# Rework of the neighbourhood-attention probability and value path, the V projection's PSUM accumulation, the opening loads and the tail of the gate schedule

A Trainium2 kernel in Tile, reviewed for correctness before it was run.

## The reference

~~~python
import math
import jax, jax.numpy as jnp
from jax import lax
import numpy as np
D_MODEL = 1024
BATCH = 1
SEQ = 512
DEPTH = 2
PLE_DIM = 256
GRID_W = 64
EPS = 1e-6
ROPE_THETA = 10000.0
HA = 4
DH_A = 64
DV_A = 2 * DH_A
WIDTH_A = HA * DV_A
QBLK = 128
CB = 512
CONV_W = 31
HC = 8
DC = 64
WIDTH_C = HC * DC
NA_KR = 8
NA_KC = 16
D_FF = int(math.ceil(8 * D_MODEL / 3 / 256) * 256)
COLS = [
    HA * 2 * DH_A,
    HA * 2 * DH_A,
    WIDTH_A,
    2 * CB,
    WIDTH_C,
    WIDTH_C,
    WIDTH_C,
    3 * D_MODEL,
]
SPLITS = list(np.cumsum(COLS)[:-1].tolist())
D_IN = int(sum(COLS))
kernel_name = "hybrid_diffattn_conformer_natten_block"
def rmsnorm(x, g):
    x32 = x.astype(jnp.float32)
    y = x32 * lax.rsqrt(jnp.mean(x32 * x32, axis=-1, keepdims=True) + EPS)
    return (y * g.astype(jnp.float32)).astype(x.dtype)
def layernorm(x, g, b):
    x32 = x.astype(jnp.float32)
    mu = jnp.mean(x32, axis=-1, keepdims=True)
    var = jnp.mean(jnp.square(x32 - mu), axis=-1, keepdims=True)
    y = (x32 - mu) * lax.rsqrt(var + EPS)
    return (y * g.astype(jnp.float32) + b.astype(jnp.float32)).astype(x.dtype)
def rope_tables(seq, dim):
    inv = 1.0 / (ROPE_THETA ** (jnp.arange(0, dim, 2, dtype=jnp.float32) / dim))
    ang = jnp.arange(seq, dtype=jnp.float32)[:, None] * inv[None, :]
    ang = jnp.concatenate([ang, ang], axis=-1)
    return jnp.cos(ang), jnp.sin(ang)
def apply_rope(x, cos, sin):
    half = x.shape[-1] // 2
    x1, x2 = x[..., :half], x[..., half:]
    rot = jnp.concatenate([-x2, x1], axis=-1)
    return (x.astype(jnp.float32) * cos + rot.astype(jnp.float32) * sin).astype(x.dtype)
def diff_attention(qa, ka, va, lq1, lk1, lq2, lk2, subln_g, lam_init, cos, sin):
    B, S, _ = qa.shape
    q = qa.reshape(B, S, HA, 2, DH_A).transpose(0, 2, 3, 1, 4)
    k = ka.reshape(B, S, HA, 2, DH_A).transpose(0, 2, 3, 1, 4)
    v = va.reshape(B, S, HA, DV_A).transpose(0, 2, 1, 3)
    q = apply_rope(q, cos, sin)
    k = apply_rope(k, cos, sin)
    f32 = jnp.float32
    lam = (jnp.exp(jnp.sum(lq1.astype(f32) * lk1.astype(f32)))
           - jnp.exp(jnp.sum(lq2.astype(f32) * lk2.astype(f32))) + lam_init)
    scale = DH_A ** -0.5
    nb = S // QBLK
    qb = q.reshape(B, HA, 2, nb, QBLK, DH_A).transpose(3, 0, 1, 2, 4, 5)
    def block(qi):
        s = jnp.einsum('bhcqd,bhckd->bhcqk', qi, k).astype(f32) * scale
        a = jax.nn.softmax(s, axis=-1)
        a = (a[:, :, 0] - lam * a[:, :, 1]).astype(v.dtype)
        return jnp.einsum('bhqk,bhkd->bhqd', a, v)
    o = lax.map(block, qb)
    o = o.transpose(1, 2, 0, 3, 4).reshape(B, HA, S, DV_A)
    o = rmsnorm(o, subln_g) * (1.0 - lam_init)
    return o.transpose(0, 2, 1, 3).reshape(B, S, WIDTH_A)
def conformer_conv(u, conv_w, conv_b, cln_g, cln_b):
    a, g = jnp.split(u, 2, axis=-1)
    z = a * jax.nn.sigmoid(g)
    z = lax.conv_general_dilated(
        z, conv_w.astype(z.dtype), window_strides=(1,),
        padding=[(CONV_W // 2, CONV_W // 2)],
        dimension_numbers=('NWC', 'WIO', 'NWC'),
        feature_group_count=CB)
    z = z + conv_b
    z = layernorm(z, cln_g, cln_b)
    return jax.nn.silu(z)
def neighbourhood_attention(qc, kc, vc, rpb):
    B, S, _ = qc.shape
    R = S // GRID_W
    KR = min(NA_KR, R)
    q = qc.reshape(B, R, GRID_W, HC, DC).transpose(1, 0, 3, 2, 4)
    k = kc.reshape(B, R, GRID_W, HC, DC).transpose(0, 3, 1, 2, 4)
    v = vc.reshape(B, R, GRID_W, HC, DC).transpose(0, 3, 1, 2, 4)
    cols = jnp.arange(GRID_W)
    cs = jnp.clip(cols - NA_KC // 2, 0, GRID_W - NA_KC)
    col_idx = cs[:, None] + jnp.arange(NA_KC)[None, :]
    col_off = col_idx - cols[:, None] + (NA_KC - 1)
    scale = DC ** -0.5
    def row(args):
        q_r, r = args
        rstart = jnp.clip(r - KR // 2, 0, R - KR)
        kr = lax.dynamic_slice_in_dim(k, rstart, KR, axis=2)
        vr = lax.dynamic_slice_in_dim(v, rstart, KR, axis=2)
        kn = kr[:, :, :, col_idx]
        vn = vr[:, :, :, col_idx]
        s = jnp.einsum('bhwd,bhrwcd->bhwrc', q_r, kn).astype(jnp.float32) * scale
        row_off = rstart + jnp.arange(KR) - r + (NA_KR - 1)
        bias = rpb[:, row_off[:, None, None], col_off[None, :, :]]
        s = s + bias.transpose(0, 2, 1, 3)[None].astype(jnp.float32)
        a = jax.nn.softmax(s.reshape(B, HC, GRID_W, KR * NA_KC), axis=-1)
        a = a.reshape(B, HC, GRID_W, KR, NA_KC).astype(vn.dtype)
        return jnp.einsum('bhwrc,bhrwcd->bhwd', a, vn)
    o = lax.map(row, (q, jnp.arange(R)))
    return o.transpose(1, 0, 3, 2, 4).reshape(B, S, WIDTH_C)
def setup_inputs(seed: int = 0) -> dict:
    key = jax.random.key(seed)
    ks = iter(jax.random.split(key, 32))
    L, D = DEPTH, D_MODEL
    def nrm(shape, scale):
        return jax.random.normal(next(ks), shape, jnp.float32) * scale
    def gain(shape):
        return 1.0 + nrm(shape, 0.02)
    return {
        "x": nrm((BATCH, SEQ, D), 1.0),
        "p": nrm((DEPTH, BATCH, SEQ, PLE_DIM), 1.0),
        "norm_mix": gain((L, D)),
        "w_in": nrm((L, D, D_IN), D ** -0.5),
        "lam_q1": nrm((L, DH_A), 0.1),
        "lam_k1": nrm((L, DH_A), 0.1),
        "lam_q2": nrm((L, DH_A), 0.1),
        "lam_k2": nrm((L, DH_A), 0.1),
        "subln_g": gain((L, DV_A)),
        "conv_w": nrm((L, CONV_W, 1, CB), CONV_W ** -0.5),
        "conv_b": nrm((L, CB), 0.02),
        "cln_g": gain((L, CB)),
        "cln_b": nrm((L, CB), 0.02),
        "rpb": nrm((L, HC, 2 * NA_KR - 1, 2 * NA_KC - 1), 0.02),
        "w_br_a": nrm((L, WIDTH_A, D), WIDTH_A ** -0.5),
        "w_br_b": nrm((L, CB, D), CB ** -0.5),
        "w_br_c": nrm((L, WIDTH_C, D), WIDTH_C ** -0.5),
        "w_o": nrm((L, D, D), D ** -0.5),
        "norm_ffn": gain((L, D)),
        "w_ffn_gate": nrm((L, D, D_FF), D ** -0.5),
        "w_ffn_up": nrm((L, D, D_FF), D ** -0.5),
        "w_ffn_down": nrm((L, D_FF, D), D_FF ** -0.5),
        "norm_ple": gain((L, D)),
        "w_ple_in": nrm((L, PLE_DIM, D), PLE_DIM ** -0.5),
        "w_ple_gate": nrm((L, D, D), D ** -0.5),
        "norm_final": gain((D,)),
    }
def reference(x, p, norm_mix, w_in, lam_q1, lam_k1, lam_q2, lam_k2, subln_g,
              conv_w, conv_b, cln_g, cln_b, rpb, w_br_a, w_br_b, w_br_c, w_o,
              norm_ffn, w_ffn_gate, w_ffn_up, w_ffn_down, norm_ple, w_ple_in,
              w_ple_gate, norm_final):
    S = x.shape[1]
    cos, sin = rope_tables(S, DH_A)
    for i in range(DEPTH):
        lam_init = 0.8 - 0.6 * math.exp(-0.3 * i)
        h = rmsnorm(x, norm_mix[i])
        proj = h @ w_in[i]
        qa, ka, va, glu_in, qc, kc, vc, gates = jnp.split(proj, SPLITS, axis=-1)
        ya = diff_attention(qa, ka, va, lam_q1[i], lam_k1[i], lam_q2[i], lam_k2[i],
                            subln_g[i], lam_init, cos, sin)
        yb = conformer_conv(glu_in, conv_w[i], conv_b[i], cln_g[i], cln_b[i])
        yc = neighbourhood_attention(qc, kc, vc, rpb[i])
        ga, gb, gc = jnp.split(jax.nn.sigmoid(gates), 3, axis=-1)
        merged = (ga * (ya @ w_br_a[i]) + gb * (yb @ w_br_b[i])
                  + gc * (yc @ w_br_c[i]))
        x = x + merged @ w_o[i]
        h = rmsnorm(x, norm_ffn[i])
        x = x + (jax.nn.silu(h @ w_ffn_gate[i]) * (h @ w_ffn_up[i])) @ w_ffn_down[i]
        h = rmsnorm(x, norm_ple[i])
        x = x + jax.nn.sigmoid(h @ w_ple_gate[i]) * (p[i] @ w_ple_in[i])
    return rmsnorm(x, norm_final)
_drawn_inputs = setup_inputs
def setup_inputs(seed=0):
    import zlib
    import numpy as np
    out = dict(_drawn_inputs(seed))
    spreads = {}
    factors = {'norm_mix': 2.743,
     'subln_g': 5.781,
     'conv_b': 3.297,
     'cln_g': 5.805,
     'cln_b': 6.187,
     'rpb': 8.0,
     'norm_ffn': 3.454,
     'norm_ple': 8.0,
     'norm_final': 2.804}
    for name, (base, spread) in spreads.items():
        noise = np.random.default_rng([zlib.crc32(name.encode()), seed]).standard_normal(out[name].shape)
        drawn = base * np.exp(spread * noise) if base else spread * noise
        out[name] = __import__('jax').numpy.asarray(drawn.astype(out[name].dtype))
    for name, factor in factors.items():
        out[name] = (out[name] * factor).astype(out[name].dtype)
    return out
~~~

## The kernel before

This version passed the check below.

Parts that the change does not touch are left out, as marked.

~~~python
import math
import numpy as np
import concourse.bass as bass
import concourse.bacc as bacc
import concourse.tile as tile
from concourse import mybir
from concourse.bass_utils import run_bass_kernel_spmd
from concourse.masks import make_identity
F32 = mybir.dt.float32
F32R = mybir.dt.float32r
I32 = mybir.dt.int32
AF = mybir.ActivationFunctionType
ALU = mybir.AluOpType
AX = mybir.AxisListType
PSUM = bass.MemoryType.PSUM
DRAM = bass.MemoryType.DRAM
P = 128
L = 2
S = 512
GW = 64
GR = 8
D = 1024
KD = 8
HA = 4
HC = 8
CB = 512
CONV_W = 31
HALO = CONV_W // 2
NA_KR = 8
NA_KC = 16
NW = 256
KEY0 = (0, 64, 192, 256)
PLE = 256
DFF = 2816
NFB = DFF // P
HB = NFB // 2
EPS = 1e-6
OFF_QA, OFF_KA, OFF_VA, OFF_GLU = 0, 512, 1024, 1536
OFF_QC, OFF_KC, OFF_VC, OFF_G = 2560, 3072, 3584, 4096
FILL = -1.0e30
PAR_L = 8 + 8 + 8 + 1 + 4 + 4 + 4 + 4 * CONV_W
PAR = L * PAR_L + 8
WARM = 10
BG = dict(glu=4, natten=3, diff=1, gatec=2, branchc=1, gateb=4, mergea=3, mergea2=2)
GAP = 144
BACC = dict(dynamic_dma_scratch_size=1024)
def lam_init(i):
    return 0.8 - 0.6 * math.exp(-0.3 * i)
class Net:
# ... lines 50 to 76 left out
    def tick(self):
# ... lines 78 to 81 left out
        if self.queue and max(self.free, self.queue[0][0]) <= self.now:
# ... lines 83 to 86 left out
            self.phase = old
    def later(self, gen, delay, gap):
        self.queue.append((self.now + delay, gen, self.phase, gap))
    def drain(self, e):
        while e in self.live:
            self.step(e)
# ... lines 93 to 104 left out
    def sb(self, tag, shape, dt=F32, bufs=None):
        return self.pool.tile(shape, dt, name=self.nm(tag), tag=tag, bufs=bufs or self.bufs[tag])
    def parts_of(self, tag, shape, n, dt=F32):
        t = self.sb(tag, [P, n, *shape], dt)
        return [t[:, k] for k in range(n)]
    def ps(self, tag, shape=(P, 512), dt=F32):
        return self.psum.tile(list(shape), dt, name=self.nm(tag), tag=tag, bufs=self.pbufs[tag])
    def act(self, out, in_, func, table=None, **kw):
        i = self.nc.scalar.activation(out, in_, func, **kw)
        if table is not None:
            if table != self.act_set:
                self.act_prev, self.act_now, self.act_set = self.act_now, [], table
            for q in self.act_prev:
                self.tc.add_manual_dep(
# ... lines 119 to 126 left out
    def stt(self, out, a, s, b, op0, op1):
        return self.nc.vector.scalar_tensor_tensor(out, a, s, b, op0, op1)
    def split(self, hi, lo, src):
        self.act(hi, src, AF.Copy)
        self.tt(lo, src, hi.bitcast(F32), ALU.subtract)
    def weights(self, ap, n):
# ... lines 133 to 138 left out
        return hi, lo
    def mm3(self, out, wh, wl, ah, al, first, last):
        mm = self.nc.tensor.matmul
        mm(out, wh, ah, start=first, stop=False)
        mm(out, wh, al, start=False, stop=False)
        mm(out, wl, ah, start=False, stop=last)
    def gemm(self, out, ap, acts, first=True, last=True):
        n = len(acts)
        for o in range(0, n, 8):
            c = min(8, n - o)
            wh, wl = self.weights(ap[:, o * P:(o + c) * P], c * P)
            for k in range(c):
# ... lines 151 to 155 left out
                self.chunk()
    def norm(self, sq, n, waits, done, spread=True, eps=None):
        nc = self.nc
        yield waits[0]
        st = self.ps("tr", (P, 4, P))
        for c in range(4):
# ... lines 162 to 170 left out
        nc.gpsimd.tensor_tensor(col, ms, self.power, ALU.pow)
        yield waits[1]
        bc = self.ps("tr", (P, 4, P))
        for c in range(4):
# ... lines 175 to 184 left out
    def main_norm(self, sq, waits=(2, 2)):
        self.col = self.rb = None
        self.run(self.norm(sq, D, waits, self.rows))
    def spread(self, bc):
        r = self.sb("r", [P, 512])
        self.act(r, bc, AF.Copy)
        return r
    def operand(self, x, g, h):
        if isinstance(h, str):
            h = self.sb(h, [P, 2, 512], F32R)
        self.act(h[:, 0, :], x, AF.Copy, scale=g)
        self.stt(h[:, 1, :], x, g, h[:, 0, :].bitcast(F32), ALU.mult, ALU.subtract)
        return h
    def norm_chunk(self, k, x, g, tag, st):
        if k == KD - 1:
            self.sumsq(k, x, st)
        h = self.operand(x, g, tag)
        if k < KD - 1:
            self.sumsq(k, x, st)
        return h
    def sumsq(self, k, x, st):
        if k == 0:
            st.append(self.sb("ss", [P, 512]))
            self.act(st[0], x, AF.Square)
        else:
            q = self.sb("t", [P, 512])
            self.act(q, x, AF.Square)
            self.tt(st[0], st[0], q, ALU.add)
    def build(self):
        nc, tc, a = self.nc, self.tc, self.a
        self.bufs = dict(wr=2, wh=3, wl=3, h=8, qk=2, kh=2, v=4, pt=2, y=5, z=5, x=4, t=8, rp=4,
                         e=4, a=3, r=4, ss=1, sm=8, rc=4, b=4, s=8)
        self.bg, self.w_ahead = BG, 400
        self.pbufs = dict(mm=3, sc=2, tr=2, av=1)
        with tc.tile_pool(name="sb", bufs=1) as self.pool, \
                tc.tile_pool(name="ps", bufs=1, space=PSUM) as self.psum, \
                tc.tile_pool(name="dr", bufs=1, space=DRAM) as dram:
            xs = dram.tile([KD, P, 512], F32, name="xs")
            with tc.manual_schedule(engines={mybir.EngineType.PE}):
                h = self.opening()
                xsrc = a["xT"]
                for i in range(L):
                    h = self.layer(i, h, xsrc, xs)
                    xsrc = xs
    def opening(self):
        nc, a = self.nc, self.a
        self.parts = self.sb("par", [P, PAR], bufs=1)
        self.small()
        nc.scalar.dma_start(self.parts, a["par"])
        xc = [t for _ in range(KD // 2) for t in self.parts_of("x", [512], 2)]
        for k in range(2):
            nc.scalar.dma_start(xc[k], a["xT"][k])
        self.consts()
        warm = self.ps("av")
        for _ in range(WARM):
            nc.tensor.matmul(warm, self.zero_r, self.zero_r[:, None, :].to_broadcast([P, 4, P]),
                             start=True, stop=True)
        blocks = []
        lows = [t for _ in range(2) for t in self.parts_of("qk", [1024], 2, F32R)]
        raws = {"t": [self.sb("t", [P, 256]) for _ in range(4)],
                "rp": [self.sb("rp", [P, 256]) for _ in range(4)],
                "e": [self.sb("e", [P, 512]) for _ in range(4)]}
        for m in range(4):
            src = a["w_in"][0, (OFF_GLU + (0 if m % 2 else CB)) // P + m // 2]
            blocks.append((src, self.sb("y", [P, 1024], F32R), lows[m],
                           self.ps("sc" if m == 3 else "mm")))
        self.first = [b[3] for b in blocks]
        h, st = [], []
        self.phase = "glu"
        for k in range(KD):
            if k > 1:
                nc.sync.dma_start(xc[k], a["xT"][k])
            pieces = {0: (0, 256, "t"), 2: (256, 512, "rp"), 4: (512, 1024, "e")}
            if k == 0:
                h.append(self.operand(xc[k], self.par(0, "mix", k), "h"))
            if k in pieces:
                c0, c1, tag = pieces[k]
                for m, (src, wh, wl, _) in enumerate(blocks):
                    raw = raws[tag][m]
                    nc.sync.dma_start(raw, src[:, c0:c1])
                    self.split(wh[:, c0:c1], wl[:, c0:c1], raw)
            if k:
                h.append(self.operand(xc[k], self.par(0, "mix", k), "h"))
            s = slice(k * P, k * P + P)
            for src, wh, wl, ps in blocks:
                self.mm3(ps, wh[:, s], wl[:, s], h[k][:, 0, :], h[k][:, 1, :],
                         k == 0, k == KD - 1)
            if k:
                self.sumsq(k - 1, xc[k - 1], st)
            if k == KD - 1:
                self.sumsq(k, xc[k], st)
                self.main_norm(st[0], (1, 1))
            self.tick()
        self.p0 = self.tc.cur_priority
        return h
    def small(self):
        for tag in ("ident", "ones"):
            self.sb(tag, [P, P], bufs=1)
        for tag in ("onesr", "zeror"):
            self.sb(tag, [P, P], F32R, bufs=1)
        for tag, n in (("b", NW), ("s", 10), ("sm", 8), ("rc", 4)):
            self.sb(tag, [P, n])
        for tag, n in (("lam", 2 * L), ("nlam", L), ("subg", L), ("power", 4)):
            self.sb(tag, [P, n], bufs=1)
        self.sb("gap", [P, GAP], bufs=1)
    def par(self, i, name, k=0):
        off = {"mix": 0, "ffn": 8, "ple": 16, "sub": 24, "cb": 25, "lg": 29, "lb": 33, "cw": 37}
        c = L * PAR_L + k if name == "fin" else i * PAR_L + off[name] + k
        return self.parts[:, c:c + 1]
    def consts(self):
        nc, a = self.nc, self.a
        self.ident = self.sb("ident", [P, P], bufs=1)
        make_identity(nc, self.ident)
        self.power = self.sb("power", [P, 4], bufs=1)
        nc.vector.memset(self.power, -0.5)
        self.ones = self.sb("ones", [P, P], bufs=1)
        nc.vector.memset(self.ones, 1.0)
        self.act(self.sb("rc", [P, 1]), self.ones[:, 0:1], AF.Sigmoid, table="sigmoid")
        self.ones_r = self.sb("onesr", [P, P], F32R, bufs=1)
        nc.vector.tensor_copy(self.ones_r, self.ones)
        self.zero_r = self.sb("zeror", [P, P], F32R, bufs=1)
        nc.vector.tensor_scalar(self.zero_r, self.ones, 0.0, None, ALU.mult)
    def lambdas(self):
        nc, a = self.nc, self.a
        lv = self.sb("t", [P, 2, 2 * L * 64])
        nc.sync.dma_start(lv, a["lam"])
        pr = self.sb("t", [P, 2 * L, 64])
        self.tt(pr, lv[:, 0, :].rearrange("p (a b) -> p a b", b=64),
                lv[:, 1, :].rearrange("p (a b) -> p a b", b=64), ALU.mult)
        ls = self.sb("lam", [P, 2 * L], bufs=1)
        nc.vector.tensor_reduce(out=ls, in_=pr, op=ALU.add, axis=AX.X)
        self.act(ls, ls, AF.Exp, table="exp")
        self.nlam = self.sb("nlam", [P, L], bufs=1)
        self.tt(self.nlam, ls[:, 0:L], ls[:, L:2 * L], ALU.subtract)
        self.subg = self.sb("subg", [P, L], bufs=1)
        for i in range(L):
            v = self.nlam[:, i:i + 1]
            nc.vector.tensor_scalar(v, v, lam_init(i), -1.0, ALU.add, ALU.mult)
            nc.vector.tensor_scalar(self.subg[:, i:i + 1], self.par(i, "sub"),
                                    1.0 - lam_init(i), None, ALU.mult)
    def layer(self, i, h, xsrc, xs):
        self.i, self.h = i, h
        zs, cs = [], []
        self.todo = self.taps(zs, cs)
        self.glu(zs)
        if i == 0:
            self.lambdas()
        yc, ya, yb = [], [], []
        sn, sd = {}, {}
        self.natten_in(0, sn, yc)
# ... lines 335 to 338 left out
        self.natten_in(3, sn, yc)
        acc, gb = [], []
        self.diff_in(0, sd, ya)
        self.diff_v(0, sd)
        self.diff_in(1, sd, ya)
        self.gate_c(acc, 0)
        self.diff_in(2, sd, ya)
        self.diff_v(1, sd)
        self.diff_in(3, sd, ya)
        for m in range(1, KD):
            self.gate_c(acc, m)
        for m in range(2):
            self.gate_b(gb, m)
        for g in acc + gb:
            self.act(g, g, AF.Sigmoid, table="sigmoid")
        self.branch_c(acc, yc)
        for m in range(2, KD):
            self.gate_b(gb, m)
            self.act(gb[m], gb[m], AF.Sigmoid, table="sigmoid")
        self.merge_a(ya, acc, cs, yb)
        mg = self.merge_b(yb, acc, gb)
        x, h = self.w_o(mg, xsrc)
        pairs = self.inputs()
        h = self.ffn(h, x)
        return self.ple(h, x, xs, pairs)
    def proj(self, col0, tag="mm"):
        if self.first:
            return self.first.pop(0)
        ps = self.ps(tag)
        self.gemm(ps, self.a["w_in"][self.i, col0 // P], self.h)
        return ps
    def glu(self, zs):
        self.phase = "glu"
        nc = self.nc
        for j in range(4):
            sg, ta = self.sb("t", [P, 512]), self.sb("t", [P, 512])
            z = self.sb("z", [P, GW + 2 * HALO, GR])
            zs.append(z)
            pg = self.proj(OFF_GLU + CB + j * P, "sc" if self.i == 0 and j == 2 else "mm")
            def gate(pg=pg, sg=sg):
                self.tt(sg, pg, self.rb, ALU.mult)
                self.act(sg, sg, AF.Sigmoid, table="sigmoid")
            self.ready(gate)
            pa = self.proj(OFF_GLU + j * P)
            def value(j=j, pa=pa, sg=sg, ta=ta, z=z):
                self.tt(ta, pa, self.rb, ALU.mult)
                mid = z[:, HALO:HALO + GW, :]
                zc = self.tt(mid.rearrange("p a b -> p (a b)"), ta, sg, ALU.mult)
                nc.vector.memset(z[:, 0:HALO, 0:1], 0.0)
                nc.vector.memset(z[:, HALO + GW:, GR - 1:GR], 0.0)
                nc.vector.tensor_copy(z[:, 0:HALO, 1:GR], z[:, GW:GW + HALO, 0:GR - 1])
                nc.vector.tensor_copy(z[:, HALO + GW:, 0:GR - 1], z[:, HALO:2 * HALO, 1:GR])
                if j:
                    self.background(zc, self.bg["glu"])
            self.ready(value)
    def taps(self, zs, cs):
        for j, z in enumerate(zs):
            zf = z.rearrange("p a b -> p (a b)")
            c = self.sb("z", [P, 512])
            cs.append(c)
            for d in range(CONV_W):
                w = self.par(self.i, "cw", j * CONV_W + d)
                src = zf[:, d * GR:d * GR + 512]
                if d == 0:
                    yield self.nc.vector.tensor_scalar(c, src, w, self.par(self.i, "cb", j),
                                                       ALU.mult, ALU.add)
                else:
                    yield self.stt(c, src, w, c, ALU.mult, ALU.add)
    def background(self, after, n):
        ph, self.phase = self.phase, "conv"
        for _ in range(n):
            i = next(self.todo, None)
            if i is not None:
                self.tc.add_manual_dep(
                    i.ins, after.ins.name,
                    mybir.DependencyInfo(mybir.DependencyClass.NoSync, mybir.DependencyReason.DATA),
                    reason="background")
        self.phase = ph
    def conv(self, cs, ys):
        self.phase = "conv"
        nc, i = self.nc, self.i
        for _ in self.todo:
            pass
        sm = self.sb("ss", [P, 512])
        self.tt(sm, cs[0], cs[1], ALU.add)
        self.tt(sm, sm, cs[2], ALU.add)
        self.tt(sm, sm, cs[3], ALU.add)
        yield 2
        mu = self.ps("tr")
        nc.tensor.matmul(mu, self.ones, sm, start=True, stop=True)
        st = []
        for j, c in enumerate(cs):
            self.stt(c, mu, -1.0 / CB, c, ALU.mult, ALU.add)
            self.sumsq(j, c, st)
        def done(col, rb):
            for j, c in enumerate(cs):
                self.tt(c, c, rb, ALU.mult)
                sg = self.sb("t", [P, 512])
                self.act(sg, c, AF.Sigmoid, table="sigmoid",
                         scale=self.par(i, "lg", j), bias=self.par(i, "lb", j))
                self.nc.vector.tensor_scalar(c, c, self.par(i, "lg", j), self.par(i, "lb", j),
                                             ALU.mult, ALU.add)
                if j % 2 == 0:
                    two = self.parts_of("qk", [2, 512], 2, F32R)
                y = two[j % 2]
                self.tt(c, c, sg, ALU.mult)
                self.split(y[:, 0, :], y[:, 1, :], c)
                ys.append(y)
        yield from self.norm(st[0], CB, (3, 2), done)
    def values(self, ap):
        mm = self.nc.tensor.matmul
        accs = [self.ps("mm", (P, 2, 256)) for _ in range(2)]
        for acc in accs:
            mm(acc.rearrange("p a b -> p (a b)"), self.zero_r,
               self.ones_r[:, None, :].to_broadcast([P, 4, P]), start=True, stop=False)
        for o in range(0, KD, 4):
            wh, wl = self.weights(ap[:, o * 256:(o + 4) * 256], 1024)
            for k in range(o, o + 4):
                s = slice((k - o) * 256, (k - o + 1) * 256)
                for t in range(4):
                    out = accs[t // 2][:, t % 2, :]
                    ts = slice(t * P, (t + 1) * P)
                    mm(out, self.h[k][:, 0, ts], wh[:, s], start=False, stop=False)
                    mm(out, self.h[k][:, 0, ts], wl[:, s], start=False, stop=False)
                    mm(out, self.h[k][:, 1, ts], wh[:, s], start=False,
                       stop=k == KD - 1 and t % 2 == 1)
                self.chunk()
                self.chunk()
        vs = []
        for acc in accs:
            u = len(vs)
            v = self.sb("v", [P, 2, 2, 256], F32R)
            for t in range(2):
                r = self.col[:, 2 * u + t:2 * u + t + 1]
                self.act(v[:, t, 0, :], acc[:, t, :], AF.Copy, scale=r)
                self.stt(v[:, t, 1, :], acc[:, t, :], r, v[:, t, 0, :].bitcast(F32),
                         ALU.mult, ALU.subtract)
            vs.append(v)
        return vs
    def natten_in(self, pr, st, ys):
        self.phase = "natten"
        if pr == 0:
            st["r8"] = self.sb("r", [P, 512])
            self.ready(lambda: self.act(st["r8"], self.rb, AF.Copy, scale=0.125))
        st4 = self.sb("qk", [P, 4, 512], F32R)
        k2 = self.sb("x", [P, 2, 512], F32R)
        for s, off in enumerate((OFF_QC, OFF_KC)):
            ps = self.proj(off + pr * P)
            r = self.rb if s else st["r8"]
            t = self.sb("t", [P, 512])
            self.background(self.tt(t, ps, r, ALU.mult), self.bg["natten"])
            self.stack(t, st4[:, 2 * s:2 * s + 2], k2 if s else None)
        box = {}
        ys.append(self.sb("y", [P, 2, 512], F32R))
        for n in range(4):
            self.later(self.natten_unit(pr, n // 2, n % 2, st4, k2, st, box, ys[pr]), 5, 1)
    def stack(self, t, one, two):
        nat = self.sb("kh", [P, 512], F32R)
        low = t.bitcast(F32R)
        self.split(nat, low, t)
        for n, part in enumerate((nat, low)):
            for st, r in ((one, 64 * n), (two, 64 - 64 * n)):
                for u in range(2):
                    if st is not None:
                        self.nc.sync.dma_start(st[r:r + 64, u].bitcast(F32),
                                               part[64 * u:64 * u + 64].bitcast(F32))
    def natten_v(self, g, st):
        self.phase = "natten"
        vs = self.values(self.a["w_vc"][self.i, g])
        edge = [vs[1][0:64, 0], vs[0][64:128, 1]]
        vd = self.parts_of("x", [2, 256], 2, F32R)
        for n in range(2):
            for o in range(0, P, 64):
                for part, v in enumerate(vd):
                    self.nc.sync.dma_start(v[o:o + 64, n].bitcast(F32), edge[n][:, part].bitcast(F32))
        st["v", g] = vs, vd
    def natten_unit(self, pr, half, u, st4, k2, st, box, y):
        mm = self.nc.tensor.matmul
        nc, i = self.nc, self.i
        head = 2 * pr + u
        es = []
        for t in range(2):
            qt = 2 * half + t
            sc = self.ps("sc", (P, NW))
            self.scores(sc, st4, k2, u, slice(qt * P, (qt + 1) * P),
                        slice(KEY0[qt], KEY0[qt] + NW))
            b = self.sb("b", [P, NW])
            nc.sync.dma_start(b, self.a["bias"][i, head, qt])
            m = self.sb("s", [P, 4])
            nc.vector.tensor_tensor_reduce(
                out=b, in0=sc, in1=b, scale=-1.0, scalar=3.0e38,
                op0=ALU.add, op1=ALU.min, accum_out=m[:, 0:1])
            wide = half != t
            e = self.sb("e", [P, NW + 64 * wide])
            own = slice(64 * (qt == 1), 64 * (qt == 1) + NW)
            if wide:
                pad = slice(0, 64) if qt == 1 else slice(NW, NW + 64)
                nc.gpsimd.memset(e[:, pad], 0.0)
            self.act(e[:, own], b, AF.Exp, table="exp", scale=-1.0, bias=m[:, 0:1],
                     accum_out=m[:, 1:2])
            nc.vector.reciprocal(m[:, 2:3], m[:, 1:2])
            self.act(e[:, own], e[:, own], AF.Copy, scale=m[:, 2:3])
            es.append(e)
        yield 2
        pt = self.ps("tr", (P, 2, 256))
        pt2 = self.ps("tr", (P, P))
        p2 = self.sb("a", [P, 256], F32R)
        for t, e in enumerate(es):
            qt = 2 * half + t
            c0 = 64 * (qt == 2)
            ts = slice(t * P, (t + 1) * P)
            if qt == 2:
                nc.tensor.transpose(pt2, e[:, 0:P], self.ident)
            for c in range(2):
                nc.tensor.transpose(pt[:, c, ts], e[:, c0 + c * P:c0 + (c + 1) * P], self.ident)
            if qt == 1:
                nc.tensor.transpose(pt2, e[:, NW - 64:NW + 64], self.ident)
            if half == t:
                nc.gpsimd.memset(p2[:, ts].bitcast(F32), 0.0)
            else:
                ws = ts
        pp = self.sb("pt", [P, 2, 512], F32R)
        ptf = pt.rearrange("p a b -> p (a b)")
        self.split(pp[:, 0, :], pp[:, 1, :], ptf)
        er, eo = (slice(0, 64), slice(64, P))[::1 if half else -1]
        self.split(p2[er, ws], p2[eo, ws], pt2[er])
        yield 2
        vs, vd = st["v", pr // 2]
        if u == 0:
            box[half] = self.ps("av", (P, 2, 256))
        av = box[half]
        hc = (pr % 2) * P
        cols = slice(hc, hc + P)
        out = av[:, u, :]
        for n in range(2):
            v = vs[half][:, n]
            pv = pp[:, :, n * 256:(n + 1) * 256]
            self.mm3(out, v[:, 0, cols], v[:, 1, cols],
                     pv[:, 0, :], pv[:, 1, :], n == 0, False)
        mm(out, vd[0][:, half, cols], p2, start=False, stop=False)
        mm(out, vd[1][:, half, cols], p2, start=False, stop=True)
        qs = slice(half * 256, half * 256 + 256)
        rs = slice(64 * u, 64 * u + 64)
        self.split(y[rs, 0, qs], y[rs, 1, qs], av[rs, u, :])
    def gate_c(self, acc, m):
        self.phase = "gatec"
        ps = self.proj(OFF_G + 2 * D + m * P)
        if m % 2 == 0:
            acc += self.parts_of("x", [512], 2)
        self.background(self.tt(acc[m], ps, self.rb, ALU.mult), self.bg["gatec"])
    def branch_c(self, acc, ys):
        self.phase = "branchc"
        for m in range(KD):
            ps = self.ps("mm")
            self.gemm(ps, self.a["w_br_c"][self.i, m], ys)
            self.background(self.tt(acc[m], acc[m], ps, ALU.mult), self.bg["branchc"])
    def merge_a(self, ys, acc, cs, yb):
        for m in range(KD):
            self.phase = "mergea"
            if m == 4:
                conv = self.run(self.conv(cs, yb))
            ps = self.proj(OFF_G + m * P)
            g = self.sb("t", [P, 512])
            self.background(self.tt(g, ps, self.rb, ALU.mult), self.bg["mergea"])
            self.act(g, g, AF.Sigmoid, table="sigmoid")
            pb = self.ps("mm")
            self.gemm(pb, self.a["w_br_a"][self.i, m], ys)
            self.tt(g, g, pb, ALU.mult)
            self.background(self.tt(acc[m], acc[m], g, ALU.add), self.bg["mergea2"])
        self.drain(conv)
    def gate_b(self, gs, m):
        self.phase = "gateb"
        ps = self.proj(OFF_G + D + m * P)
        if m % 2 == 0:
            gs += self.parts_of("v", [512], 2)
        self.background(self.tt(gs[m], ps, self.rb, ALU.mult), self.bg["gateb"])
    def merge_b(self, ys, acc, gs):
        self.phase = "mergeb"
        out = []
        for m in range(KD):
            pb = self.ps("mm")
            self.gemm(pb, self.a["w_br_b"][self.i, m], ys)
            self.tt(gs[m], gs[m], pb, ALU.mult)
            self.tt(acc[m], acc[m], gs[m], ALU.add)
            mg = self.sb("y" if m < 5 else "v", [P, 2, 512], F32R)
            self.split(mg[:, 0, :], mg[:, 1, :], acc[m])
            out.append(mg)
        return out
    def scores(self, out, st4, k2, u, qs, ks):
        for n, st in enumerate((st4[:, 2 + u], k2[:, u])):
            self.nc.tensor.matmul(out, st4[:, u, qs], st[:, ks], start=n == 0, stop=n == 1)
    def diff_in(self, head, st, ys):
        self.phase = "diff"
        if head == 0:
            st["tabs"] = []
            for t in range(2):
                c = self.sb("r", [P, 512])
                self.nc.sync.dma_start(c, self.a["rope"][t])
                self.tt(c, c, self.rb, ALU.mult)
                st["tabs"].append(c)
        st4 = self.sb("qk", [P, 4, 512], F32R)
        k2 = self.sb("x", [P, 2, 512], F32R)
        for s, off in enumerate((OFF_QA, OFF_KA)):
            ps = self.proj(off + head * P)
            raw, rot = self.sb("rp", [P, 512]), self.sb("rp", [P, 512])
            self.act(raw, ps, AF.Copy, scale=1.0 if s else 0.125)
            for b in range(4):
                o = b ^ 1
                self.nc.sync.dma_start(rot[32 * b:32 * b + 32], raw[32 * o:32 * o + 32])
            self.background(self.tt(raw, raw, st["tabs"][0], ALU.mult), self.bg["diff"])
            self.tt(rot, rot, st["tabs"][1], ALU.mult)
            self.tt(raw, raw, rot, ALU.add)
            self.stack(raw, st4[:, 2 * s:2 * s + 2], k2 if s else None)
        box = dict(s0=self.sb("sm", [P, 4]))
        for qt in range(4):
            self.later(self.diff_unit(head, qt, st4, k2, st, box, ys), 6, 2)
    def diff_v(self, g, st):
        self.phase = "diff"
        st["v", g] = self.values(self.a["w_va"][self.i, g])
    def diff_unit(self, head, qt, st4, k2, st, box, ys):
        nc, i = self.nc, self.i
        half, t = qt // 2, qt % 2
        box[qt] = self.probs(st4, k2, qt, box["s0"])
        if t == 0:
            return
        yield 3
        ats = [box[2 * half], box[2 * half + 1]]
        pps = []
        for kp in range(2):
            pt = self.ps("tr", (P, 2, 256))
            for u in range(2):
                for t in range(2):
                    kc = 2 * kp + u
                    nc.tensor.transpose(pt[:, u, t * P:(t + 1) * P],
                                        ats[t][:, kc * P:(kc + 1) * P], self.ident)
            pp = self.sb("pt", [P, 2, 2, 256], F32R)
            self.split(pp[:, 0], pp[:, 1], pt)
            pps.append(pp)
        yield 2
        if half == 0:
            box["av"] = self.ps("av")
        av = box["av"]
        cs = slice((head % 2) * P, (head % 2) * P + P)
        for kp in range(2):
            for u in range(2):
                v = st["v", head // 2][kp][:, u]
                self.mm3(av[:, half * 256:half * 256 + 256], v[:, 0, cs], v[:, 1, cs],
                         pps[kp][:, 0, u], pps[kp][:, 1, u], kp * 2 + u == 0, kp * 2 + u == 3)
        if half == 0:
            return
        eps = self.sb("sm", [P, 4])
# ... lines 690 to 699 left out
        yield from self.norm(sq, P, (1, 2), done, spread=False, eps=eps)
    def probs(self, st4, k2, qt, s0):
        nc, i = self.nc, self.i
        qs = slice(qt * P, (qt + 1) * P)
# ... lines 704 to 808 left out
    def final(self, h, x, pairs, hn, most):
# ... lines 810 to 815 left out
        sums = self.ps("tr", (P, 2, 4))
        def products(out, w, acts, half, ks):
            s = slice(half * 256, half * 256 + 256)
            for k in ks:
                a = acts[k] if isinstance(acts[k], tuple) else (acts[k][:, 0, :], acts[k][:, 1, :])
                c = slice(k * P, (k + 1) * P)
                self.mm3(out, w[0][:, c], w[1][:, c], a[0][:, s], a[1][:, s],
                         k == 0, k == len(acts) - 1)
        def total(n, src, cs):
            for c in cs:
                nc.tensor.matmul(sums[:, n, c:c + 1], src[:, c * P:(c + 1) * P],
                                 self.ones[:, 0:1], start=True, stop=True)
        def turn(tag, n, c):
# ... lines 829 to 831 left out
            return o.rearrange("p a b -> p (a b)")
        def gate(pg, half):
            s = slice(half * 256, half * 256 + 256)
            self.tt(g[:, s], pg, self.rb[:, s], ALU.mult)
            self.act(g[:, s], g[:, s], AF.Sigmoid, table="sigmoid")
        def rest(pi, half):
            s = slice(half * 256, half * 256 + 256)
            self.tt(g[:, s], g[:, s], pi, ALU.mult)
            self.tt(x[:, s], x[:, s], g[:, s], ALU.add)
            self.act(sq[:, s], x[:, s], AF.Square)
            self.act(hn[m][:, s], x[:, s], AF.Copy, scale=self.par(0, "fin", m))
        def column(half):
            cs = slice(2 * half, 2 * half + 2)
            ms = self.sb("sm", [P, 2])
# ... lines 846 to 883 left out
def _blocks(w):
    k, m = w.shape[-2:]
    lead = w.shape[:-2]
    n = len(lead)
    w = w.reshape(*lead, k // P, P, m // P, P)
    w = w.transpose(*range(n), n + 2, n + 1, n, n + 3)
    return np.ascontiguousarray(w).reshape(*lead, m // P, P, (k // P) * P)
def _vblocks(w):
    w = w.reshape(L, KD, P, 2, 256).transpose(0, 3, 2, 1, 4)
    return np.ascontiguousarray(w).reshape(L, 2, P, KD * 256)
def _cols(v):
    v = v.reshape(-1, v.shape[-1])
    return v.reshape(v.shape[0], -1, P).transpose(2, 0, 1).reshape(P, -1)
def _token_order():
    t = np.arange(S)
    return (t % GR) * GW + t // GR
def _rope_tables():
    inv = np.float32(1.0) / (10000.0 ** (np.arange(0, 64, 2) / 64)).astype(np.float32)
    ang = np.arange(S, dtype=np.float32)[:, None] * inv[None, :]
    ang = np.concatenate([ang, ang], axis=-1)
    cos, sin = np.cos(ang), np.sin(ang)
    sin[:, :32] = -sin[:, :32]
    n = _token_order()
    return np.ascontiguousarray(
        np.stack([np.concatenate([c[n].T, c[n].T], axis=0) for c in (cos, sin)])).astype(np.float32)
def _bias_tiles(rpb):
    t = np.arange(S)
    w, r = t // GR, t % GR
    cs = np.clip(w - NA_KC // 2, 0, GW - NA_KC)
    out = np.full((L, HC, 4, P, NW), FILL, dtype=rpb.dtype)
    for qt in range(4):
        q = np.arange(qt * P, (qt + 1) * P)
        k = np.arange(NW) + KEY0[qt]
        ro = r[k][None, :] - r[q][:, None] + NA_KR - 1
        co = w[k][None, :] - w[q][:, None] + NA_KC - 1
        ok = (w[k][None, :] >= cs[q][:, None]) & (w[k][None, :] < cs[q][:, None] + NA_KC)
        out[:, :, qt] = np.where(ok, rpb[:, :, np.where(ok, ro, 0), np.where(ok, co, 0)],
                                 out[:, :, qt])
    return out
def _layout(v):
    n = _token_order()
    f = {k: np.asarray(a) for k, a in v.items()}
    w_in = f["w_in"]
    par = []
    for i in range(L):
        par += [_cols(f["norm_mix"][i]), _cols(f["norm_ffn"][i]), _cols(f["norm_ple"][i]),
                _cols(f["subln_g"][i]), _cols(f["conv_b"][i]), _cols(f["cln_g"][i]),
                _cols(f["cln_b"][i]),
                f["conv_w"][i, :, 0, :].reshape(CONV_W, 4, P).transpose(2, 1, 0).reshape(P, -1)]
    par.append(_cols(f["norm_final"]))
    lam = np.stack([np.stack([f["lam_q1"], f["lam_q2"]]), np.stack([f["lam_k1"], f["lam_k2"]])])
    down = f["w_ffn_down"].reshape(L, 2, HB * P, D)
    return {
        "xT": np.ascontiguousarray(f["x"][0][n].T).reshape(KD, P, S),
        "pT": np.ascontiguousarray(f["p"][:, 0][:, n].transpose(0, 2, 1)).reshape(L, 2, P, S),
        "par": np.ascontiguousarray(np.concatenate(par, axis=1)),
        "lam": np.ascontiguousarray(np.broadcast_to(lam.reshape(1, 2, 2 * L * 64), (P, 2, 2 * L * 64))),
        "rope": _rope_tables(),
        "bias": _bias_tiles(f["rpb"]),
        "w_in": _blocks(w_in),
        "w_va": _vblocks(w_in[:, :, OFF_VA:OFF_VA + 512]),
# ... lines 945 to 955 left out
def kernel(**inputs):
    arrays = _layout(inputs)
    nc = bacc.Bacc("TRN2", target_bir_lowering=False, num_devices=1, **BACC)
    a = {n: nc.dram_tensor(n, x.shape, mybir.dt.from_np(x.dtype), kind="ExternalInput").ap()
         for n, x in arrays.items()}
    a["out"] = nc.dram_tensor("out", (S, D), F32, kind="ExternalOutput").ap()
# ... lines 962 to 969 left out
~~~

## The change

The change shortens the neighbourhood attention's tensor work. V copies shifted by 64 tokens let every query tile use its 256-key window as two plain 128-key blocks, so the padded probabilities, the extra transpose and the edge products go away. The V projection drops its zeroing matmuls: one start flag per PSUM bank opens both halves. The bias comes in one DMA per pair of query tiles, issued early. The opening loads only the gains it needs first, and two gate projections move behind `merge_a` to cover the latency of the convolution's layernorm.

~~~diff
--- before.py
+++ after.py
@@ -212,9 +212,9 @@
             self.tt(st[0], st[0], q, ALU.add)
     def build(self):
         nc, tc, a = self.nc, self.tc, self.a
         self.bufs = dict(wr=2, wh=3, wl=3, h=8, qk=2, kh=2, v=4, pt=2, y=5, z=5, x=4, t=8, rp=4,
-                         e=4, a=3, r=4, ss=1, sm=8, rc=4, b=4, s=8)
+                         e=4, a=3, r=4, ss=1, sm=8, rc=4, b=2, s=8)
         self.bg, self.w_ahead = BG, 400
         self.pbufs = dict(mm=3, sc=2, tr=2, av=1)
         with tc.tile_pool(name="sb", bufs=1) as self.pool, \
                 tc.tile_pool(name="ps", bufs=1, space=PSUM) as self.psum, \
@@ -229,13 +229,15 @@
     def opening(self):
         nc, a = self.nc, self.a
         self.parts = self.sb("par", [P, PAR], bufs=1)
         self.small()
-        nc.scalar.dma_start(self.parts, a["par"])
+        mix = slice(0, KD)
+        nc.scalar.dma_start(self.parts[:, mix], a["par"][:, mix])
         xc = [t for _ in range(KD // 2) for t in self.parts_of("x", [512], 2)]
-        for k in range(2):
-            nc.scalar.dma_start(xc[k], a["xT"][k])
+        nc.scalar.dma_start(xc[0], a["xT"][0])
         self.consts()
+        nc.scalar.dma_start(xc[1], a["xT"][1])
+        nc.scalar.dma_start(self.parts[:, KD:], a["par"][:, KD:])
         warm = self.ps("av")
         for _ in range(WARM):
             nc.tensor.matmul(warm, self.zero_r, self.zero_r[:, None, :].to_broadcast([P, 4, P]),
                              start=True, stop=True)
@@ -281,9 +283,9 @@
         for tag in ("ident", "ones"):
             self.sb(tag, [P, P], bufs=1)
         for tag in ("onesr", "zeror"):
             self.sb(tag, [P, P], F32R, bufs=1)
-        for tag, n in (("b", NW), ("s", 10), ("sm", 8), ("rc", 4)):
+        for tag, n in (("b", 2 * NW), ("s", 10), ("sm", 8), ("rc", 4)):
             self.sb(tag, [P, n])
         for tag, n in (("lam", 2 * L), ("nlam", L), ("subg", L), ("power", 4)):
             self.sb(tag, [P, n], bufs=1)
         self.sb("gap", [P, GAP], bufs=1)
@@ -292,8 +294,10 @@
         c = L * PAR_L + k if name == "fin" else i * PAR_L + off[name] + k
         return self.parts[:, c:c + 1]
     def consts(self):
         nc, a = self.nc, self.a
+        self.zero_r = self.sb("zeror", [P, P], F32R, bufs=1)
+        nc.vector.memset(self.zero_r.bitcast(F32), 0.0)
         self.ident = self.sb("ident", [P, P], bufs=1)
         make_identity(nc, self.ident)
         self.power = self.sb("power", [P, 4], bufs=1)
         nc.vector.memset(self.power, -0.5)
@@ -301,10 +305,8 @@
         nc.vector.memset(self.ones, 1.0)
         self.act(self.sb("rc", [P, 1]), self.ones[:, 0:1], AF.Sigmoid, table="sigmoid")
         self.ones_r = self.sb("onesr", [P, P], F32R, bufs=1)
         nc.vector.tensor_copy(self.ones_r, self.ones)
-        self.zero_r = self.sb("zeror", [P, P], F32R, bufs=1)
-        nc.vector.tensor_scalar(self.zero_r, self.ones, 0.0, None, ALU.mult)
     def lambdas(self):
         nc, a = self.nc, self.a
         lv = self.sb("t", [P, 2, 2 * L * 64])
         nc.sync.dma_start(lv, a["lam"])
@@ -351,12 +353,16 @@
             self.gate_b(gb, m)
         for g in acc + gb:
             self.act(g, g, AF.Sigmoid, table="sigmoid")
         self.branch_c(acc, yc)
-        for m in range(2, KD):
+        for m in range(2, KD - 2):
             self.gate_b(gb, m)
             self.act(gb[m], gb[m], AF.Sigmoid, table="sigmoid")
-        self.merge_a(ya, acc, cs, yb)
+        conv = self.merge_a(ya, acc, cs, yb)
+        for m in range(KD - 2, KD):
+            self.gate_b(gb, m)
+            self.act(gb[m], gb[m], AF.Sigmoid, table="sigmoid")
+        self.drain(conv)
         mg = self.merge_b(yb, acc, gb)
         x, h = self.w_o(mg, xsrc)
         pairs = self.inputs()
         h = self.ffn(h, x)
@@ -422,9 +428,9 @@
         sm = self.sb("ss", [P, 512])
         self.tt(sm, cs[0], cs[1], ALU.add)
         self.tt(sm, sm, cs[2], ALU.add)
         self.tt(sm, sm, cs[3], ALU.add)
-        yield 2
+        yield 4
         mu = self.ps("tr")
         nc.tensor.matmul(mu, self.ones, sm, start=True, stop=True)
         st = []
         for j, c in enumerate(cs):
@@ -447,22 +453,21 @@
         yield from self.norm(st[0], CB, (3, 2), done)
     def values(self, ap):
         mm = self.nc.tensor.matmul
         accs = [self.ps("mm", (P, 2, 256)) for _ in range(2)]
-        for acc in accs:
-            mm(acc.rearrange("p a b -> p (a b)"), self.zero_r,
-               self.ones_r[:, None, :].to_broadcast([P, 4, P]), start=True, stop=False)
         for o in range(0, KD, 4):
             wh, wl = self.weights(ap[:, o * 256:(o + 4) * 256], 1024)
             for k in range(o, o + 4):
                 s = slice((k - o) * 256, (k - o + 1) * 256)
                 for t in range(4):
                     out = accs[t // 2][:, t % 2, :]
                     ts = slice(t * P, (t + 1) * P)
-                    mm(out, self.h[k][:, 0, ts], wh[:, s], start=False, stop=False)
-                    mm(out, self.h[k][:, 0, ts], wl[:, s], start=False, stop=False)
+                    mm(out, self.h[k][:, 0, ts], wh[:, s], start=k == 0 and t % 2 == 0,
+                       stop=False, skip_group_check=True)
+                    mm(out, self.h[k][:, 0, ts], wl[:, s], start=False, stop=False,
+                       skip_group_check=True)
                     mm(out, self.h[k][:, 1, ts], wh[:, s], start=False,
-                       stop=k == KD - 1 and t % 2 == 1)
+                       stop=k == KD - 1 and t % 2 == 1, skip_group_check=True)
                 self.chunk()
                 self.chunk()
         vs = []
         for acc in accs:
@@ -504,80 +509,53 @@
                                                part[64 * u:64 * u + 64].bitcast(F32))
     def natten_v(self, g, st):
         self.phase = "natten"
         vs = self.values(self.a["w_vc"][self.i, g])
-        edge = [vs[1][0:64, 0], vs[0][64:128, 1]]
-        vd = self.parts_of("x", [2, 256], 2, F32R)
-        for n in range(2):
-            for o in range(0, P, 64):
-                for part, v in enumerate(vd):
-                    self.nc.sync.dma_start(v[o:o + 64, n].bitcast(F32), edge[n][:, part].bitcast(F32))
-        st["v", g] = vs, vd
+        ws = [*self.parts_of("x", [2, 256], 2, F32R), self.sb("t", [P, 2, 256], F32R)]
+        at = lambda n: vs[n // 2][:, n % 2]
+        for n, w in enumerate(ws):
+            for r, v in ((0, at(n)[64:P]), (64, at(n + 1)[0:64])):
+                self.nc.sync.dma_start(w[r:r + 64].bitcast(F32), v.bitcast(F32))
+        st["v", g] = [(at(0), at(1)), (ws[0], ws[1]), (ws[1], ws[2]), (at(2), at(3))]
     def natten_unit(self, pr, half, u, st4, k2, st, box, y):
-        mm = self.nc.tensor.matmul
         nc, i = self.nc, self.i
         head = 2 * pr + u
+        b = self.sb("b", [P, 2, NW])
+        with self.tc.high_priority(offset=100):
+            nc.sync.dma_start(b, self.a["bias"][i, head, half])
         es = []
         for t in range(2):
             qt = 2 * half + t
             sc = self.ps("sc", (P, NW))
             self.scores(sc, st4, k2, u, slice(qt * P, (qt + 1) * P),
                         slice(KEY0[qt], KEY0[qt] + NW))
-            b = self.sb("b", [P, NW])
-            nc.sync.dma_start(b, self.a["bias"][i, head, qt])
             m = self.sb("s", [P, 4])
             nc.vector.tensor_tensor_reduce(
-                out=b, in0=sc, in1=b, scale=-1.0, scalar=3.0e38,
+                out=b[:, t], in0=sc, in1=b[:, t], scale=-1.0, scalar=3.0e38,
                 op0=ALU.add, op1=ALU.min, accum_out=m[:, 0:1])
-            wide = half != t
-            e = self.sb("e", [P, NW + 64 * wide])
-            own = slice(64 * (qt == 1), 64 * (qt == 1) + NW)
-            if wide:
-                pad = slice(0, 64) if qt == 1 else slice(NW, NW + 64)
-                nc.gpsimd.memset(e[:, pad], 0.0)
-            self.act(e[:, own], b, AF.Exp, table="exp", scale=-1.0, bias=m[:, 0:1],
+            e = self.sb("e", [P, NW])
+            self.act(e, b[:, t], AF.Exp, table="exp", scale=-1.0, bias=m[:, 0:1],
                      accum_out=m[:, 1:2])
             nc.vector.reciprocal(m[:, 2:3], m[:, 1:2])
-            self.act(e[:, own], e[:, own], AF.Copy, scale=m[:, 2:3])
+            self.act(e, e, AF.Copy, scale=m[:, 2:3])
             es.append(e)
         yield 2
-        pt = self.ps("tr", (P, 2, 256))
-        pt2 = self.ps("tr", (P, P))
-        p2 = self.sb("a", [P, 256], F32R)
+        pt = self.ps("tr", (P, 4, P))
         for t, e in enumerate(es):
-            qt = 2 * half + t
-            c0 = 64 * (qt == 2)
-            ts = slice(t * P, (t + 1) * P)
-            if qt == 2:
-                nc.tensor.transpose(pt2, e[:, 0:P], self.ident)
             for c in range(2):
-                nc.tensor.transpose(pt[:, c, ts], e[:, c0 + c * P:c0 + (c + 1) * P], self.ident)
-            if qt == 1:
-                nc.tensor.transpose(pt2, e[:, NW - 64:NW + 64], self.ident)
-            if half == t:
-                nc.gpsimd.memset(p2[:, ts].bitcast(F32), 0.0)
-            else:
-                ws = ts
-        pp = self.sb("pt", [P, 2, 512], F32R)
-        ptf = pt.rearrange("p a b -> p (a b)")
-        self.split(pp[:, 0, :], pp[:, 1, :], ptf)
-        er, eo = (slice(0, 64), slice(64, P))[::1 if half else -1]
-        self.split(p2[er, ws], p2[eo, ws], pt2[er])
+                nc.tensor.transpose(pt[:, 2 * t + c], e[:, c * P:(c + 1) * P], self.ident)
+        pp = self.sb("pt", [P, 2, 4, P], F32R)
+        self.split(pp[:, 0], pp[:, 1], pt)
         yield 2
-        vs, vd = st["v", pr // 2]
         if u == 0:
             box[half] = self.ps("av", (P, 2, 256))
         av = box[half]
         hc = (pr % 2) * P
         cols = slice(hc, hc + P)
-        out = av[:, u, :]
-        for n in range(2):
-            v = vs[half][:, n]
-            pv = pp[:, :, n * 256:(n + 1) * 256]
-            self.mm3(out, v[:, 0, cols], v[:, 1, cols],
-                     pv[:, 0, :], pv[:, 1, :], n == 0, False)
-        mm(out, vd[0][:, half, cols], p2, start=False, stop=False)
-        mm(out, vd[1][:, half, cols], p2, start=False, stop=True)
+        for t in range(2):
+            for c, v in enumerate(st["v", pr // 2][2 * half + t]):
+                self.mm3(av[:, u, t * P:(t + 1) * P], v[:, 0, cols], v[:, 1, cols],
+                         pp[:, 0, 2 * t + c], pp[:, 1, 2 * t + c], c == 0, c == 1)
         qs = slice(half * 256, half * 256 + 256)
         rs = slice(64 * u, 64 * u + 64)
         self.split(y[rs, 0, qs], y[rs, 1, qs], av[rs, u, :])
     def gate_c(self, acc, m):
@@ -594,9 +572,9 @@
             self.background(self.tt(acc[m], acc[m], ps, ALU.mult), self.bg["branchc"])
     def merge_a(self, ys, acc, cs, yb):
         for m in range(KD):
             self.phase = "mergea"
-            if m == 4:
+            if m == 5:
                 conv = self.run(self.conv(cs, yb))
             ps = self.proj(OFF_G + m * P)
             g = self.sb("t", [P, 512])
             self.background(self.tt(g, ps, self.rb, ALU.mult), self.bg["mergea"])
@@ -604,9 +582,9 @@
             pb = self.ps("mm")
             self.gemm(pb, self.a["w_br_a"][self.i, m], ys)
             self.tt(g, g, pb, ALU.mult)
             self.background(self.tt(acc[m], acc[m], g, ALU.add), self.bg["mergea2"])
-        self.drain(conv)
+        return conv
     def gate_b(self, gs, m):
         self.phase = "gateb"
         ps = self.proj(OFF_G + D + m * P)
         if m % 2 == 0:
@@ -650,9 +628,9 @@
             self.tt(raw, raw, rot, ALU.add)
             self.stack(raw, st4[:, 2 * s:2 * s + 2], k2 if s else None)
         box = dict(s0=self.sb("sm", [P, 4]))
         for qt in range(4):
-            self.later(self.diff_unit(head, qt, st4, k2, st, box, ys), 6, 2)
+            self.later(self.diff_unit(head, qt, st4, k2, st, box, ys), 6 if head else 7, 2)
     def diff_v(self, g, st):
         self.phase = "diff"
         st["v", g] = self.values(self.a["w_va"][self.i, g])
     def diff_unit(self, head, qt, st4, k2, st, box, ys):
@@ -918,9 +896,10 @@
         co = w[k][None, :] - w[q][:, None] + NA_KC - 1
         ok = (w[k][None, :] >= cs[q][:, None]) & (w[k][None, :] < cs[q][:, None] + NA_KC)
         out[:, :, qt] = np.where(ok, rpb[:, :, np.where(ok, ro, 0), np.where(ok, co, 0)],
                                  out[:, :, qt])
-    return out
+    out = out.reshape(L, HC, 2, 2, P, NW).transpose(0, 1, 2, 4, 3, 5)
+    return np.ascontiguousarray(out)
 def _layout(v):
     n = _token_order()
     f = {k: np.asarray(a) for k, a in v.items()}
     w_in = f["w_in"]
~~~

## The check

The check is the build for the chip, then a run in the instruction-level simulator with its race detector on. The run must end, and the outputs must be finite and agree with the reference within bounds. The ways it can end:

A. it passes
B. a data race: two accesses to the same memory (SBUF, PSUM or DRAM) that nothing orders, a PSUM bank conflict among them
C. a semaphore race: a wait that different increments can meet, or an increment or clear that is not ordered with a wait and can change what the wait sees
D. deadlock or hang: instructions wait on each other for ever, whether the build finds the cycle, the simulator stops, or the run times out
E. NaN or inf turns up in an output or on the way
F. wrong values: finite, but they differ from the reference by more than the check allows
G. a read of memory that was never written or still holds another tile's data, or an access out of bounds
H. the build refuses the kernel: no space, an operand or instruction that the hardware rules do not allow, or a check of the builder such as low-precision accumulation
I. the chip stops the program with an error

## The review, before the run

**PSUM accumulation in `values` (least trusted).** Each `acc` is one bank holding two 256-column halves. The only start is `start=k == 0 and t % 2 == 0`, which fires once per bank, at t=0 and at t=2.
- The Trainium skill's PSUM page says such a matmul clears the written bits of the whole 2 KiB bank on the quadrants it writes. A later matmul without the flag overwrites where the bit is clear.
- The output has 128 partitions, so all four quadrants are covered. The t=0 products set bits only on columns 0–255, so the first t=1 product overwrites 256–511 and the rest add.
- PE runs in code order under `manual_schedule`, so the start always comes first. No second start hits the bank before `acc` is read.
- The remaining risk is a builder or simulator that treats the unflagged first write as a read. `skip_group_check=True` addresses the group check.

**`av` in `natten_unit`.** Four groups (u, t) share a bank, each with its own start. Each group's six matmuls are contiguous with no `yield` between them, so a later start clears only bits of finished groups. `diff_unit` already does this with its two halves.

**Window algebra.** `KEY0 = (0, 64, 192, 256)`.
- qt=0 needs tokens 0–255: `at(0), at(1)`.
- qt=1 needs 64–191 and 192–319: `ws[0], ws[1]`.
- qt=2 needs 192–319 and 320–447: `ws[1], ws[2]`.
- qt=3 needs 256–511: `at(2), at(3)`.
- The two DMAs per `w` put `at(n)[64:P]` on partitions 0–63 and `at(n + 1)[0:64]` on 64–127, which is the right order. `pt[:, 2 * t + c]` pairs with block c of tile t.

**Bias layout.** `reshape(L, HC, 2, 2, P, NW).transpose(0, 1, 2, 4, 3, 5)` gives (layer, head, half, partition, t, key). So `bias[i, head, half]` is [P, 2, NW], matching `b`.

**Slots.**
- `b`: 2 × 512 floats replace 4 × 256, so space is equal and two units are still in flight. A unit's `b` frees after its second Exp. That needs `e` slots, freed by transposes of a unit two earlier, so no cycle appears.
- `t`: `ws[2]` holds one of 8 slots per value group, at most two at once. `natten_in` needs two more. The DMA that first writes it depends only on earlier PE work.
- `x`: still one tile per value group, as the old `vd`.
- `tr`: one tile per unit instead of two. `a` loses a user.
- `v`: gate pairs 0–2 hold three slots. The pair for m=6 takes a slot left by the second `diff_v`, whose readers precede `merge_a`. `merge_b` takes `v` at m=5, 6, 7, after the earlier pairs are consumed.

**Generator timing.** The head-0 delay goes from 6 to 7. If a tick is four chunks (an inference from the visible code), the last head's probabilities move from about tick 36 to 37 after the first `diff_in`, and its output is appended near tick 45. `merge_a` now starts near 56 instead of 60, so `ya` still has four entries. The fourth `acc` tile waits on the last `k2`. That ties up two `mm` slots while the third keeps turning over.

**Convolution.** It starts at m=5, waits 4 and then 3 and 2 ticks, and `self.drain(conv)` still runs before `merge_b` reads `yb`. The untaken taps are flushed by `for _ in self.todo`. Later `background` calls get `None`. `self.h` and `self.rb` stay live for the moved gates, because `w_o` allocates later.

**Opening.** `self.par(0, "mix", k)` reads columns 0–7, exactly the first DMA. The second fills `KD:` and later readers wait on it. `zero_r` is memset through a float32 view before the warm matmuls. The old `p2` was zeroed the same way and fed a float32r matmul, so the form has a precedent.

**Numerics.** The same hi/lo products are formed, except the lo/lo term of the old edge products. Masked keys still get weight 0 after Exp.

**Residual doubt.** `high_priority(offset=100)` and `skip_group_check` are not used elsewhere in the visible code.

Chances: A 80%, B 2%, C 1%, D 5%, E 1%, F 3%, G 3%, H 4%, I 1%.

Forecast: A

## The result

The version passed the check. It also gave the right result on a Trainium2 chip.

## Which parts matter

Each of these was run through the same check:

- the change without its part at lines 216 to 238 (from `e=4, a=3, r=4, ss=1, sm=8, rc=4, b=4, s=8)`) of the kernel before: was refused by the build ("ValueError: Not enough space for pool "sb" with 224.875 kb per partition, max_allocated=0 in MemoryType.SB. There was 222.8740234375 kb per partition left /   Pool allocated at kernel.py:219 /   line 940, in kernel: Net(nc, tc, a).build()")
- the change without its part at lines 525 to 598 (from `b = self.sb("b", [P, NW])`) of the kernel before: was refused by the build ("AssertionError: in_.size() = 65536, out.size() = 32768 in_.shape = (128, 2, 256), out.shape = (128, 256) /   line 86, in tick: self.run(gen) /   line 67, in run: self.step(e)")

## Why

The version passed, so this explains why the risky places hold. Two of them are touched by the runs with a part left out. The rest is argued from the code and the skill pages.

**SBUF space and the `b` slots.** The bias tile doubles to `[P, 2, NW]`, which is 512 floats or 2 KiB per partition. The change pairs that with `b=2`, so the tag still takes 4 KiB, as four slots of 256 floats did.
- Putting lines 216 to 238 back restores `b=4` at the larger tile, 8 KiB in all. The build refused it: 224.875 kb wanted, 222.8740234375 kb left.
- That part also holds the opening loads, but they allocate nothing, so the slot count explains the refusal.
- By subtraction the passing version needs 220.875 kb, about 2 kb under the limit. Three slots would come to 222.875 kb and miss by one byte (arithmetic, not run).

**Bias layout against its reader.** `_bias_tiles` now returns (layer, head, half, partition, t, key), and `self.a["bias"][i, head, half]` is (128, 2, 256), the shape of `b`. With lines 525 to 598 put back, the old `[P, NW]` tile met that input. The build stopped on `in_.shape = (128, 2, 256), out.shape = (128, 256)`. The host layout and the unit body must change together.

**One start per bank in `values`.** Each `acc` is one bank with two column halves, and `start=k == 0 and t % 2 == 0` fires once in each.
- The Trainium skill's PSUM page says a start clears the written bits of the whole bank on the quadrants written, and that a later matmul overwrites where a bit is clear.
- So t=1's first product overwrites its clear columns, and every later one adds.
- Dropping `t % 2 == 0` would let t=1's start clear t=0's bits. At k=1 the t=0 half would overwrite its k=0 sum, giving finite wrong V (not run).

**Shifted V.** `KEY0` is (0, 64, 192, 256). The tiles in `ws` start at tokens 64, 192 and 320, each spanning 128. Query tile 1 uses 64–191 and 192–319, and tile 2 uses 192–319 and 320–447. Both match their score windows, and `pt[:, 2 * t + c]` pairs block c with the c-th value tile. Exchanging the row offsets 0 and 64 in `(0, at(n)[64:P])` and `(64, at(n + 1)[0:64])` would pair probabilities with values 64 tokens away (not run).

**Four groups in the `av` bank.** Each (u, t) group's six matmuls follow one another with no `yield`. A later start therefore clears only the bits of finished groups, and their data stays.

**Early bias load.** By its name, `high_priority(offset=100)` changes priority only. Tile still tracks the slot's earlier readers, and the race detector passed the run.

**Gates after `merge_a`.** `self.drain(conv)` still stands before `merge_b` reads `yb`. `merge_b` takes `v` slots at m = 5, 6 and 7, when gate pairs 0, 1 and 2 have been consumed (after m = 1, 3 and 5). `conv` flushes the remaining taps, and `background` guards against an exhausted generator with `if i is not None`.

**Opening.** `self.par(0, "mix", k)` reads columns 0–7, exactly `slice(0, KD)`. The float32 memset of `zero_r` has a passing precedent in the old `p2`, issued there on `nc.gpsimd` and here on `nc.vector`.

**Not settled.** No run isolates `values`, the `ws` tiles, the `zero_r` memset, the moved gates or the changed delays. Whether `values` would pass the check without `skip_group_check=True` was not run. How much slack the slots have against a deadlock is not shown.

## On a chip

A simulator pass alone leaves open what PSUM's written bits hold when the kernel starts: the Trainium skill's PSUM page says that on the chip they persist from the previous kernel. The start flag on the first matmul of each bank makes that state irrelevant in `values`. The result states that this version was also right on a Trainium2 chip, which covers that run and says nothing of speed.

## The review in hindsight

The forecast of A was right. The deciding step was on `values`, the place it trusted least: it counted one start per bank ("at t=0 and at t=2"). It then noted that "the t=0 products set bits only on columns 0–255, so the first t=1 product overwrites 256–511 and the rest add". That closes the wrong-value risk of dropping the zeroing matmuls.

Two other steps are borne out by the runs. "`b`: 2 × 512 floats replace 4 × 256, so space is equal" is the balance the build enforces: with four slots of the larger tile the pool no longer fits. The bias paragraph derived `[P, 2, NW]` for `bias[i, head, half]`, the very shape that the refused build reports as `(128, 2, 256)`.

The window check compared each query tile's keys with the tokens in `at` and `ws`, which settles the second way to get finite wrong values.

The generator-timing argument leans on an inferred tick length, and the review marks it as an inference. The pass agrees with its conclusion but does not confirm the tick counts. No real flaw shows.

## What to carry to other kernels

When a tile grows, multiply its new size by the slot count of its tag and compare with the old product: here four slots of the doubled tile were refused and two fit. When a host-side layout changes, find every indexed read of that array, since one reader left at the old shape stopped the build here, and a stale reader whose shape still matched would not trip that shape check. When accumulation groups share a PSUM bank on the same quadrants, check that they use disjoint columns, and that either the one start is on the first matmul issued there or each group finishes before the next one starts.
